# A change to a kernel

A Trainium2 kernel in raw Bass for eight cores. Each change is traced through the code before it is run; then its result is given, and at the end why.

## The inputs

From the reference program:

~~~python
D_MODEL = 1024
BATCH = 8
SEQ = 4096
DEPTH = 1
MEM_LEN = 256
N_MLSTM_HEADS = 4
MLSTM_HEAD_DIM = 128
MLSTM_WIDTH = N_MLSTM_HEADS * MLSTM_HEAD_DIM
CONV_WIDTH = 4
MLSTM_CHUNK = 128
N_DIFF_HEADS = 4
DIFF_QK_DIM = 64
DIFF_V_DIM = 2 * DIFF_QK_DIM
DIFF_WIDTH = N_DIFF_HEADS * DIFF_V_DIM
Q_BLOCK = 128
N_MEM_HEADS = 4
MEM_HEAD_DIM = 128
MEM_WIDTH = N_MEM_HEADS * MEM_HEAD_DIM
MIX_WIDTH = MLSTM_WIDTH + DIFF_WIDTH + MEM_WIDTH
IN_WIDTHS = (MLSTM_WIDTH, MLSTM_WIDTH, MLSTM_WIDTH,
             2 * N_DIFF_HEADS * DIFF_QK_DIM, 2 * N_DIFF_HEADS * DIFF_QK_DIM, DIFF_WIDTH, DIFF_WIDTH,
             MEM_WIDTH, MEM_WIDTH)
IN_WIDTH = 4608
NORM_EPS = 1e-6
def setup_inputs(seed: int = 0) -> dict:
    key = jax.random.key(seed)
    ks = jax.random.split(key, 24)
    nrm = jax.random.normal
    f32 = jnp.float32
    H = N_MLSTM_HEADS
    b_i = 0.1 * nrm(ks[10], (DEPTH, H), f32)
    b_f = 3.0 + 3.0 * jax.random.uniform(ks[11], (DEPTH, H), f32)
    return {
        'x': nrm(ks[0], (BATCH, SEQ, D_MODEL), f32),
        'mem': nrm(ks[1], (BATCH, MEM_LEN, D_MODEL), f32),
        'norm_g': 1.0 + 0.02 * nrm(ks[2], (DEPTH, D_MODEL), f32),
        'w_in': nrm(ks[3], (DEPTH, D_MODEL, IN_WIDTH), f32) * D_MODEL ** -0.5,
        'conv_w': nrm(ks[4], (DEPTH, CONV_WIDTH, MLSTM_WIDTH), f32) * CONV_WIDTH ** -0.5,
        'conv_b': 0.01 * nrm(ks[5], (DEPTH, MLSTM_WIDTH), f32),
        'wq_m': nrm(ks[6], (DEPTH, H, MLSTM_HEAD_DIM, MLSTM_HEAD_DIM), f32) * MLSTM_HEAD_DIM ** -0.5,
        'wk_m': nrm(ks[7], (DEPTH, H, MLSTM_HEAD_DIM, MLSTM_HEAD_DIM), f32) * MLSTM_HEAD_DIM ** -0.5,
        'wv_m': nrm(ks[8], (DEPTH, H, MLSTM_HEAD_DIM, MLSTM_HEAD_DIM), f32) * MLSTM_HEAD_DIM ** -0.5,
        'w_if': nrm(ks[9], (DEPTH, 3 * MLSTM_WIDTH, 2 * H), f32) * (3 * MLSTM_WIDTH) ** -0.5,
        'b_if': jnp.concatenate([b_i, b_f], axis=-1),
        'mnorm_g': 1.0 + 0.02 * nrm(ks[12], (DEPTH, MLSTM_WIDTH), f32),
        'skip_m': 1.0 + 0.02 * nrm(ks[13], (DEPTH, MLSTM_WIDTH), f32),
        'lam_q1': 0.1 * nrm(ks[14], (DEPTH, DIFF_QK_DIM), f32),
        'lam_k1': 0.1 * nrm(ks[15], (DEPTH, DIFF_QK_DIM), f32),
        'lam_q2': 0.1 * nrm(ks[16], (DEPTH, DIFF_QK_DIM), f32),
        'lam_k2': 0.1 * nrm(ks[17], (DEPTH, DIFF_QK_DIM), f32),
        'dnorm_g': 1.0 + 0.02 * nrm(ks[18], (DEPTH, DIFF_WIDTH), f32),
        'mem_norm_g': 1.0 + 0.02 * nrm(ks[19], (DEPTH, D_MODEL), f32),
        'w_mem_kv': nrm(ks[20], (DEPTH, D_MODEL, 2 * MEM_WIDTH), f32) * D_MODEL ** -0.5,
        'w_out': nrm(ks[21], (DEPTH, MIX_WIDTH, D_MODEL), f32) * MIX_WIDTH ** -0.5,
        'final_g': 1.0 + 0.02 * nrm(ks[22], (D_MODEL,), f32),
    }
~~~

## The kernel

This version passes the check below. Parts that the changes do not touch are left out, as marked.

~~~python
import math
from contextlib import ExitStack
import numpy as np
import concourse.bass as bass
import concourse.mybir as mybir
from concourse.bass_utils import run_bass_kernel_spmd
F32 = mybir.dt.float32
BF16 = mybir.dt.bfloat16
AF = mybir.ActivationFunctionType
ALU = mybir.AluOpType
S_LEN = 4096
D = 1024
NT = 32
# ... lines 14 to 18 left out
def build_nc():
    nc = bass.Bass("TRN2", target_bir_lowering=False)
    def din(name, shape):
        return nc.dram_tensor(name, shape, F32, kind="ExternalInput").ap()
# ... lines 23 to 38 left out
    with ExitStack() as top:
        def sbuf(es, name, shape, dt):
            return es.enter_context(nc.sbuf_tensor(name, shape, dt))
        def sem(name):
            return top.enter_context(nc.semaphore(name))
        psw = top.enter_context(nc.psum_tensor("psw", [128, 4096], F32))
        ps = [psw[:, 512 * i:512 * (i + 1)] for i in range(8)]
        cstt = sbuf(top, "cstt", [128, 512], F32)
        ident, triu, m1c, ones_f = (cstt[:, 128 * i:128 * (i + 1)] for i in range(4))
# ... lines 48 to 67 left out
def norm_stage(nc, top, sbuf, sem, ps, cst_d, par_d, wkv_v, win_v, mem_d, x_d, cstt, part,
               mask_bf, ones_bf, ident_bf, kmT, vm1, hT, wm_bf):
    NTILE = 2 + NT
# ... lines 71 to 75 left out
    with ExitStack() as es, nc.Block() as block:
# ... lines 77 to 149 left out
        def _(pe):
            pe.wait_ge(n_const, 1)
            for k in range(NTILE):
                pe.wait_ge(n_xn, k + 1)
                for half in range(2):
                    if k >= 4:
                        pe.wait_ge(n_ev, 2 * (k - 4) + half + 1)
                    psb = ps[2 * (k % 4) + half][:].bitcast(BF16)
                    for j in range(4):
                        c = 4 * half + j
                        t = pe.transpose(out=psb[:, j * 128:(j + 1) * 128], in_=xnb[k % 3][:, c * 128:(c + 1) * 128],
                                         identity=ident_bf[:])
                    t.then_inc(n_tr, 1)
            pe.wait_ge(n_wkv, 128)
            for h in range(4):
                if h < 2:
                    pe.wait_ge(n_ev, 2 * 30 + h + 1)
                else:
                    pe.wait_ge(n_kmev, h - 1)
                for c in range(8):
                    m = pe.matmul(ps[4 + h % 2][:, 0:256], lhsT=wkv_bf[:, c, h * 128:(h + 1) * 128], rhs=memT[:, c, :],
                                  start=c == 0, stop=c == 7, skip_group_check=True)
                m.then_inc(n_km, 1)
            for mt in range(2):
                pe.wait_ge(n_ev, 2 * 31 + mt + 1)
                for c in range(8):
                    m = pe.matmul(ps[6 + mt][:], lhsT=memT[:, c, mt * 128:(mt + 1) * 128], rhs=wkv_bf[:, c, 512:1024],
                                  start=c == 0, stop=c == 7, skip_group_check=True)
                m.then_inc(n_vm, 1)
def mlstm_stage(nc, sbuf, sem, ps, psw, wqkv_d, wif_d, cstt, part, ident_bf, xmy, hT, wm_bf):
    ident, triu, m1c, ones_f = (cstt[:, 128 * i:128 * (i + 1)] for i in range(4))
    NR = 3
    CX = 4
    m_w, m_halo, m_init = sem("m_w"), sem("m_halo"), sem("m_init")
    m_rot = sem("m_rot")
    m_free = [sem("m_free%d" % i) for i in range(NR)]
    m_conv, m_xcv = sem("m_conv"), sem("m_xcv")
    m_wt, m_wtc, m_mg, m_mgc = sem("m_wt"), sem("m_wtc"), sem("m_mg"), sem("m_mgc")
    m_gate, m_gtok = sem("m_gate"), sem("m_gtok")
    g_v, g_a, g_p = sem("g_v"), sem("g_a"), sem("g_p")
    l_s, l_mask, l_ab, l_up = sem("l_s"), sem("l_mask"), sem("l_ab"), sem("l_up")
# ... lines 191 to 207 stand in the diff
    def freed(kind):
        return m_free[use[kind] % NR]
    def nth(kind):
        return use[kind] // NR + 1
    with ExitStack() as es, nc.Block() as block:
        wqkv = sbuf(es, "wqkv", [128, 3, 4, 128], BF16)
        wif_bf = sbuf(es, "wif_bf", [128, 12, 8], BF16)
        mg = sbuf(es, "mg", [128, 2, 4, 8], BF16)
        xcv = sbuf(es, "xcv", [128, 4, S_LEN], BF16)
        gsc = sbuf(es, "gsc", [128, 1536], F32)
        tgb = [gsc[:, 512 * i:512 * (i + 1)].rearrange("p (h d) -> p h d", d=128) for i in range(3)]
        rows = gsc[:, 0:896].rearrange("p (i t) -> p i t", t=128)
        gsp = gsc[:, 896:1152].rearrange("p (i t) -> p i t", t=128)
        Gtok = gsc[:, 1152:1408].rearrange("p (c g) -> p c g", g=8)
        GIr, GFr, LF, Fp, U_, W2_, TH_ = [rows[:, i, :] for i in range(7)]
        colsb = sbuf(es, "colsb", [128, 8], F32)
        rowt = sbuf(es, "rowt", [1, 4, 128], F32)
        Ebc = sbuf(es, "Ebc", [128, 128], F32)
        Wt = sbuf(es, "Wt", [128, 2, 128], F32)
        qTb = [wm_bf[:, 4 * i:4 * i + 4, 0:512] for i in range(2)]
        kTb = [sbuf(es, "kT%d" % i, [128, 4, 512], BF16) for i in range(2)]
        zsb = [sbuf(es, "zs%d" % i, [128, 4, 512], BF16) for i in range(2)]
        wT = kTb[0][:].rearrange("p h t -> p (h t)")[:, 0:1536].rearrange("p (i e) -> p i e", e=128)
        caccb = [zsb[0][:].rearrange("p h t -> p (h t)").bitcast(F32)[:, 512 * i:512 * (i + 1)] for i in range(2)]
        ktb = [sbuf(es, "kt%d" % i, [128, 4, 128], BF16) for i in range(2)]
        V2b = [sbuf(es, "V2_%d" % i, [128, 4, 129], BF16) for i in range(3)]
        sqkb = [sbuf(es, "sqk%d" % i, [128, 4, 128], BF16) for i in range(2)]
        Cn = sbuf(es, "Cn", [128, 4, 129], F32)
        Cnbb = [sbuf(es, "Cnb%d" % i, [128, 4, 129], BF16) for i in range(2)]
        hsb = [sbuf(es, "hs%d" % i, [128, 4, 128], F32) for i in range(3)]
        smb = [sbuf(es, "sm%d" % i, [128, 64], F32) for i in range(2)]
        mhalf = sbuf(es, "mhalf", [128, 4], F32)
        AB = [ps[4], ps[5]]
        UP = [ps[6], ps[7]]
        ABv = psw[:, 2048:3072].rearrange("p (h x) -> p h x", x=256)[:, :, 0:129]
        UPv = psw[:, 3072:4096].rearrange("p (h x) -> p h x", x=256)[:, :, 0:129]
        def col(i):
            return colsb[:, i:i + 1]
        def xcol(t0, n):
            return slice(CX + t0, CX + t0 + n)
        def tok(c):
            return slice(c * 128, (c + 1) * 128)
        def tin(c):
            return slice((c % 4) * 128, (c % 4 + 1) * 128)
        def den_of(c):
            return smb[c % 2][:, 0:4]
        def e2_of(c):
            return smb[c % 2][:, 4:8]
        def mv_of(c):
            return smb[c % 2][:, 48:56].rearrange("p (h t) -> p h t", t=2)
        def rstd_of(c):
            return smb[c % 2][:, 56:60]
        def nmr_of(c):
            return smb[c % 2][:, 60:64]
        @block.gpsimd
        def _(pool):
            for j in range(3):
                pool.dma_start(out=wqkv[:, j, :, :], in_=wqkv_d[j].rearrange("h d e -> d h e")).then_inc(m_w, 16)
            pool.dma_start(out=wif_bf[:], in_=wif_d.rearrange("(j p) g -> p j g", p=128)).then_inc(m_w, 16)
            pool.memset(xmy[:, :, 0:CX], 0.0).then_inc(m_halo, 1)
            pool.memset(mhalf[:], -0.5)
            pool.memset(Cn[:], 0.0)
            pool.memset(Cnbb[0][:], 0.0).then_inc(m_init, 1)
            def skip_x(c):
                pool.wait_ge(m_rot, use[("k", c)] + 1)
                pool.tensor_tensor(out=xcv[:, :, tok(c)], in0=xcv[:, :, tok(c)],
                                   in1=part[:, SK:SK + 4].unsqueeze(2).to_broadcast([128, 4, 128]), op=ALU.mult).then_inc(l_xs, 1)
            def weight_column(c):
                pool.wait_ge(g_v, 16)
                if c >= 3:
                    pool.wait_ge(l_ab, c - 2)
                pool.tensor_copy(out=V2b[c % 3][:, :, 128], in_=Wt[:, 0, 4 * c:4 * c + 4]).then_inc(l_wc, 1)
            def scale(c):
                pool.wait_ge(l_ag, 4 * c + 4)
                pool.wait_ge(l_den, 3 * c + 3)
                if c >= 2:
                    pool.wait_ge(l_ln, 4 * (c - 1))
                pool.tensor_tensor(out=rstd_of(c), in0=mv_of(c)[:, :, 1], in1=e2_of(c), op=ALU.add).then_inc(l_rstd, 1)
                pool.wait_ge(l_rstd, 2 * c + 1)
                pool.tensor_tensor(out=rstd_of(c), in0=rstd_of(c), in1=mhalf[:], op=ALU.pow).then_inc(l_rstd, 1)
# ... lines 288 to 294 stand in the diff
                weight_column(c)
            for c in range(NT):
                skip_x(c)
                if c < NT - 2:
                    weight_column(c + 2)
                if c >= 2:
                    gate_out(c - 2)
                scale(c)
            gate_out(NT - 2)
            gate_out(NT - 1)
        @block.tensor
        def _(pe):
            def take(kind):
                if nth(kind) > 1:
                    pe.wait_ge(freed(kind), nth(kind) - 1)
                return bank(kind)
            def ready(kind):
                pe.wait_ge(freed(kind), nth(kind))
            def project(kind, lhs, rhs):
                o = take(kind)
                for c in range(8):
                    m = pe.matmul(o[:], lhsT=lhs(c), rhs=rhs(c), start=c == 0, stop=c == 7, skip_group_check=True)
                m.then_inc(m_rot, 1)
            def front_block(b, h):
                cols = slice(b * 512, (b + 1) * 512)
                pe.wait_ge(m_xcv, 4 * b + h + 1)
                o = take(("q", 4 * b + h))
                pe.matmul(o[:], lhsT=wqkv[:, 0, h, :], rhs=xcv[:, h, cols], start=True, stop=True,
                          skip_group_check=True).then_inc(m_rot, 1)
# ... lines 324 to 334 stand in the diff
                        src = xcv[:, h, tok(c)] if j == 1 else xmy[:, h, xcol(c * 128, 128)]
                        m = pe.matmul(o[:, h * 128:(h + 1) * 128], lhsT=src, rhs=wqkv[:, j, h, :], start=True, stop=True,
                                      skip_group_check=True)
                    m.then_inc(m_rot, 1)
            def scores(c):
                if c % 4 == 0:
                    for h in range(4):
                        ready(("q", c + h))
# ... lines 343 to 356 stand in the diff
                    oc = slice((h % 2) * 256, (h % 2) * 256 + 129)
                    m = pe.matmul(UP[h // 2][:, oc], lhsT=ktb[c % 2][:, h, :], rhs=V2b[c % 3][:, h, :], start=h % 2 == 0,
# ... lines 359 to 364 stand in the diff
                    pe.wait_ge(l_hs, c)
                    pe.wait_ge(l_den, 3 * (c - 1) + 2)
                else:
                    pe.wait_ge(m_init, 1)
                for h in range(4):
                    oc = slice((h % 2) * 256, (h % 2) * 256 + 129)
                    pe.matmul(AB[h // 2][:, oc], lhsT=sqkb[c % 2][:, h, :], rhs=V2b[c % 3][:, h, :], start=h % 2 == 0,
                              stop=False, skip_group_check=True)
                    m = pe.matmul(AB[h // 2][:, oc], lhsT=qTb[(c // 4) % 2][:, h, tin(c)], rhs=Cnbb[c % 2][:, h, :],
# ... lines 374 to 384 stand in the diff
                t = pe.transpose(out=b[:, (i % 8) * 128:(i % 8 + 1) * 128], in_=wqkv[:, i // 4, i % 4, :], identity=ident_bf[:])
            t.then_inc(m_wt, 1)
            pe.wait_ge(m_wtc, 2)
            for h in range(4):
                pe.matmul(ps[5][:, h * 8:(h + 1) * 8], lhsT=wT[:, h, :], rhs=wif_bf[:, h, :], start=True, stop=False,
                          skip_group_check=True)
                pe.matmul(ps[5][:, h * 8:(h + 1) * 8], lhsT=wT[:, 4 + h, :], rhs=wif_bf[:, 4 + h, :], start=False, stop=True,
                          skip_group_check=True)
            for h in range(4):
                m = pe.matmul(ps[6][:, h * 8:(h + 1) * 8], lhsT=wT[:, 8 + h, :], rhs=wif_bf[:, 8 + h, :], start=True, stop=True,
                              skip_group_check=True)
            m.then_inc(m_mg, 1)
            def gates(b):
                ready(("xm", 4 * b + 3))
                ready(("xm", 4 * b + 2))
                ready(("xm", 4 * b + 1))
                pe.wait_ge(m_xcv, 4 * b + 4)
                if b == 0:
                    pe.wait_ge(m_mgc, 2)
                else:
                    pe.wait_ge(m_gtok, b)
                for tt in range(4):
                    t0 = b * 512 + tt * 128
                    for h in range(4):
                        pe.matmul(ps[3][:, tt * 8:(tt + 1) * 8], lhsT=xcv[:, h, t0:t0 + 128], rhs=mg[:, 0, h, :],
                                  start=h == 0, stop=False, skip_group_check=True)
                        m = pe.matmul(ps[3][:, tt * 8:(tt + 1) * 8], lhsT=xmy[:, h, xcol(t0, 128)], rhs=mg[:, 1, h, :],
                                      start=False, stop=h == 3, skip_group_check=True)
                m.then_inc(m_gate, 1)
            for b in range(NB):
                for h in range(4):
                    project(("xm", 4 * b + h), lambda c: wm_bf[:, c, h * 128:(h + 1) * 128],
                            lambda c: hT[:, c, b * 512:(b + 1) * 512])
                if b >= 1:
                    gates(b - 1)
            gates(NB - 1)
            pe.wait_ge(g_v, 1)
            pe.transpose(out=ps[4][:, 0:128], in_=gsp[:, 0, :], identity=ident)
            pe.transpose(out=ps[4][:, 128:256], in_=gsp[:, 1, :], identity=ident).then_inc(g_p, 1)
            for h in range(4):
                front_block(0, h)
            pe.wait_ge(g_v, 4)
            pe.matmul(ps[4][:, 256:257], lhsT=m1c, rhs=rows[:, 3, 127:128], start=True, stop=True,
                      skip_group_check=True).then_inc(g_p, 1)
            pe.wait_ge(g_v, 8)
            pe.matmul(ps[4][0:1, 384:512], lhsT=rows[:, 4, 127:128], rhs=ident, start=True, stop=True,
                      skip_group_check=True).then_inc(g_p, 1)
            pe.wait_ge(g_v, 13)
            pe.matmul(ps[4][:, 257:258], lhsT=rowt[:, 1, :], rhs=ones_f[0:1, 0:1], start=True, stop=True,
                      skip_group_check=True).then_inc(g_p, 1)
            pe.matmul(ps[5][:, 0:128], lhsT=ones_f[0:1, :], rhs=rowt[:, 3, :], start=True, stop=True,
                      skip_group_check=True).then_inc(g_p, 1)
            pe.wait_ge(g_a, 5)
# ... lines 438 to 457 stand in the diff
            def evac(kind, out, func=AF.Copy, scale=1.0):
                act.wait_ge(m_rot, use[kind] + 1)
                act.activation(out=out, in_=bank(kind)[:], func=func, scale=scale).then_inc(freed(kind), 1)
            def silu_conv(b, h):
                n = 4 * b + h
                act.wait_ge(m_conv, 3 * n + 3)
                act.activation(out=xcv[:, h, b * 512:(b + 1) * 512], in_=caccb[n % 2][:], func=AF.Silu).then_inc(m_xcv, 1)
            act.wait_ge(m_halo, 1)
            for b in range(NB):
                for h in range(4):
                    n = 4 * b + h
                    if n >= 2:
                        silu_conv((n - 2) // 4, (n - 2) % 4)
                    act.wait_ge(m_rot, use[("xm", n)] + 1)
                    act.copy(out=xmy[:, h, xcol(b * 512, 512)], in_=bank(("xm", n))[:])
                    if n >= 2:
                        act.wait_ge(m_xcv, n - 1)
                    act.activation(out=caccb[n % 2][:], in_=bank(("xm", n))[:], func=AF.Identity,
                                   scale=part[:, CONVW + 4 * h + 3:CONVW + 4 * h + 4],
                                   bias=part[:, CONVB + h:CONVB + h + 1]).then_inc(freed(("xm", n)), 1)
            silu_conv(NB - 1, 2)
            silu_conv(NB - 1, 3)
            def front_block(b, h):
                p = b % 2
                if b >= 2 and h == 0:
                    act.wait_ge(l_ab, 4 * (b - 2) + 4)
# ... lines 484 to 499 stand in the diff
            act.wait_ge(g_v, 3)
            act.activation(out=LF, in_=GFr, func=AF.Exp, bias=col(0), scale=-1.0).then_inc(g_a, 1)
            act.wait_ge(g_a, 1)
            act.activation(out=LF, in_=LF, func=AF.Ln, bias=1.0).then_inc(g_a, 1)
            act.wait_ge(g_p, 5)
            act.activation(out=Ebc[:], in_=ps[5][:, 0:128], func=AF.Exp).then_inc(g_a, 1)
            act.wait_ge(g_v, 15)
            act.activation(out=W2_, in_=GIr, func=AF.Exp, bias=col(3)).then_inc(g_a, 1)
            act.activation(out=TH_, in_=Fp, func=AF.Exp, bias=col(4)).then_inc(g_a, 1)
            def carry(c):
                act.wait_ge(l_ct, c)
                if c >= 2:
                    act.wait_ge(l_ab, c - 1)
                act.copy(out=Cnbb[c % 2][:], in_=Cn[:]).then_inc(l_cnb, 1)
            def norm(c):
                act.wait_ge(l_nmr, c + 1)
# ... lines 516 to 532 stand in the diff
            dve.wait_ge(m_wt, 1)
            dve.tensor_copy(out=wT[:, 0:8, :], in_=ps[3][:].bitcast(BF16).rearrange("p (i e) -> p i e", e=128)).then_inc(m_wtc, 1)
            dve.tensor_copy(out=wT[:, 8:12, :],
                            in_=ps[4][:].bitcast(BF16)[:, 0:512].rearrange("p (i e) -> p i e", e=128)).then_inc(m_wtc, 1)
            dve.wait_ge(m_mg, 1)
            dve.tensor_copy(out=mg[:, 0, :, :], in_=ps[5][:, 0:32].rearrange("p (h g) -> p h g", g=8)).then_inc(m_mgc, 1)
            dve.tensor_copy(out=mg[:, 1, :, :], in_=ps[6][:, 0:32].rearrange("p (h g) -> p h g", g=8)).then_inc(m_mgc, 1)
            def gate_rows(b):
                dve.wait_ge(m_gate, b + 1)
                dve.tensor_copy(out=Gtok[:, b * 4:(b + 1) * 4, :],
                                in_=ps[3][:, 0:32].rearrange("p (t g) -> p t g", g=8)).then_inc(m_gtok, 1)
            for b in range(NB):
                for h in range(4):
                    n = 4 * b + h
                    ca = caccb[n % 2]
                    dve.wait_ge(freed(("xm", n)), nth(("xm", n)))
                    for j in range(3):
                        if j >= 1:
                            dve.wait_ge(m_conv, 3 * n + j)
                        dve.scalar_tensor_tensor(out=ca[:], in0=xmy[:, h, xcol(b * 512 + j - 3, 512)],
                                                 scalar=part[:, CONVW + 4 * h + j:CONVW + 4 * h + j + 1], in1=ca[:],
                                                 op0=ALU.mult, op1=ALU.add).then_inc(m_conv, 1)
                if b >= 1:
                    gate_rows(b - 1)
            gate_rows(NB - 1)
            dve.wait_ge(m_gtok, NB)
            dve.tensor_copy(out=gsp[:, 0, :].rearrange("p (c h) -> p c h", h=4), in_=Gtok[:, :, 0:4])
            dve.tensor_copy(out=gsp[:, 1, :].rearrange("p (c h) -> p c h", h=4), in_=Gtok[:, :, 4:8]).then_inc(g_v, 1)
            dve.wait_ge(g_p, 1)
            dve.tensor_copy(out=rows[:, 0:2, :], in_=ps[4][:, 0:256].rearrange("p (a t) -> p a t", t=128)).then_inc(g_v, 1)
            dve.tensor_scalar(out=col(0), in0=part[:, BFC:BFC + 1], scalar1=-1.0, scalar2=None, op0=ALU.mult).then_inc(g_v, 1)
            dve.wait_ge(g_a, 2)
            dve.tensor_tensor_scan(out=Fp, data0=LF, data1=LF, initial=0.0, op0=ALU.add, op1=ALU.bypass).then_inc(g_v, 1)
            dve.wait_ge(g_p, 2)
            dve.tensor_copy(out=col(1), in_=ps[4][:, 256:257]).then_inc(g_v, 1)
            dve.wait_ge(g_v, 5)
            dve.tensor_scalar(out=Fp, in0=Fp, scalar1=col(1), scalar2=None, op0=ALU.add).then_inc(g_v, 1)
            dve.wait_ge(g_v, 6)
            dve.scalar_tensor_tensor(out=GIr, in0=GIr, scalar=part[:, BI:BI + 1], in1=Fp, op0=ALU.add, op1=ALU.add).then_inc(g_v, 1)
            dve.wait_ge(g_v, 7)
            dve.tensor_tensor_scan(out=U_, data0=GIr, data1=GIr, initial=0.0, op0=ALU.max, op1=ALU.bypass).then_inc(g_v, 1)
# ... lines 574 to 595 left out
            def values(c):
                kind = ("v", c)
                dve.wait_ge(m_rot, use[kind] + 1)
                if c >= 3:
                    dve.wait_ge(l_ab, c - 2)
                dve.tensor_tensor(out=V2b[c % 3][:, :, 0:128], in0=bank(kind)[:].rearrange("p (h d) -> p h d", d=128),
                                  in1=Wt[:, 0, 4 * c:4 * c + 4].unsqueeze(2).to_broadcast([128, 4, 128]),
                                  op=ALU.mult).then_inc(freed(kind), 1)
            def mask(c):
                dve.wait_ge(l_s, c + 1)
                if c >= 2:
                    dve.wait_ge(l_ab, c - 1)
                dve.tensor_tensor(out=sqkb[c % 2][:], in0=ps[3][:].rearrange("p (h d) -> p h d", d=128),
                                  in1=triu.unsqueeze(1).to_broadcast([128, 4, 128]), op=ALU.mult).then_inc(l_mask, 1)
            def state(c):
                dve.wait_ge(l_up, c + 1)
                if c >= 1:
                    dve.wait_ge(l_ct, c)
                    dve.wait_ge(l_cnb, c)
                upv = UPv
                dve.tensor_tensor(out=Cn[:], in0=Cn[:], in1=upv, op=ALU.add).then_inc(l_cadd, 1)
                if c + 1 < NT:
                    dve.wait_ge(l_cadd, c + 1)
                    dve.tensor_tensor(out=Cn[:], in0=Cn[:],
                                      in1=Ebc[:, 4 * c + 4:4 * c + 8].unsqueeze(2).to_broadcast([128, 4, 129]),
                                      op=ALU.mult).then_inc(l_ct, 1)
            def finish_stats(c):
                dve.wait_ge(l_rstd, 2 * c + 2)
                dve.scalar_tensor_tensor(out=nmr_of(c), in0=mv_of(c)[:, :, 0], scalar=-1.0, in1=rstd_of(c), op0=ALU.mult,
                                         op1=ALU.mult).then_inc(l_nmr, 1)
            def outputs(c):
                abv = ABv
                sm, hs = smb[c % 2], hsb[c % 3]
                dve.wait_ge(l_ab, c + 1)
                dve.wait_ge(freed(("o", c)), nth(("o", c)))
                if c >= 2:
                    dve.wait_ge(l_ln, 4 * (c - 2) + 4)
                if c >= 3:
                    dve.wait_ge(l_y, c - 2)
                dve.scalar_tensor_tensor(out=den_of(c), in0=abv[:, :, 128], scalar=-1.0, in1=Wt[:, 1, 4 * c:4 * c + 4], op0=ALU.mult,
                                         op1=ALU.max).then_inc(l_den, 1)
                dve.scalar_tensor_tensor(out=hs[:], in0=tgb[c % 3][:], scalar=1.0, in1=abv[:, :, 0:128], op0=ALU.add,
# ... lines 638 to 643 stand in the diff
                dve.wait_ge(l_den, 3 * c + 2)
                dve.scalar_tensor_tensor(out=e2_of(c), in0=den_of(c), scalar=4.0 * EPS, in1=den_of(c), op0=ALU.mult,
                                         op1=ALU.mult).then_inc(l_den, 1)
                dve.wait_ge(l_st, 4 * c + 4)
# ... lines 648 to 677 stand in the diff
    d_init, d_lam, d_lam_a = sem("d_init"), sem("d_lam"), sem("d_lam_a")
    d_rot, d_z = sem("d_rot"), sem("d_z")
    d_rfree = [sem("d_rfree%d" % i) for i in range(8)]
    d_qk, d_exp, d_mask, d_pv, d_oev = sem("d_qk"), sem("d_exp"), sem("d_mask"), sem("d_pv"), sem("d_oev")
    d_c, d_od, d_ss, d_pow, d_on, d_y = (sem("d_" + n) for n in ("c", "od", "ss", "pow", "on", "y"))
    LA, NP, NPRO, NQ = 2, 4, 12, 5
    STEPS = [(h, g, kb) for h in range(NH) for g in range(8) for kb in range(4 * g + 4)]
    NS = len(STEPS)
    START = [i for i, (h, g, kb) in enumerate(STEPS) if kb == 0]
    END = [i for i, (h, g, kb) in enumerate(STEPS) if kb == 4 * g + 3]
    NDIAG = [sum(kb >= 4 * g for h, g, kb in STEPS[:i]) for i in range(NS + 1)]
    JOBS = [(h, b, j) for h in range(NH) for b in range(NB) for j in range(4)]
    JOB_AT = {(9 * (i - NPRO)) // 2: i for i in range(NPRO, len(JOBS))}
    TURN = LA + 7
    TURN_AT = {e + TURN: n for n, e in enumerate(END)}
    LASTIT = NS + TURN + 2
    uses = [("job", i, (7, 0, 1, 2, 3)[i % 5]) for i in range(NPRO)]
    for s in range(LASTIT):
        if s in TURN_AT:
            uses.append(("turn", TURN_AT[s], 7))
        if s in JOB_AT:
            uses.append(("job", JOB_AT[s], 7))
    where = {(kind, i): (u, bank, sum(x[2] == bank for x in uses[:u])) for u, (kind, i, bank) in enumerate(uses)}
    def done(kind, i):
        return where[kind, i][0] + 1
    def bank(kind, i):
        return where[kind, i][1]
    def nth(kind, i):
        return where[kind, i][2] + 1
    def cut(s):
        h, g, kb = STEPS[s]
        return max(0, kb - 4 * g) * 128
    with ExitStack() as es, nc.Block() as block:
        lamt = sbuf(es, "lamt", [128, 8], F32)
        j64 = sbuf(es, "j64", [128, 64], F32)
        wdb = [sbuf(es, "wd%d" % i, [128, 4, 8, 128], BF16) for i in range(2)]
        qdb = [sbuf(es, "qd%d" % i, [128, 512], BF16) for i in range(NQ)]
        kdb = [sbuf(es, "kd%d" % i, [128, S_LEN], BF16) for i in range(2)]
        V1b = [sbuf(es, "V1_%d" % i, [128, 32, 129], BF16) for i in range(2)]
        ptb = [sbuf(es, "pt%d" % i, [128, 2, 512], BF16) for i in range(NP)]
# ... lines 718 to 722 left out
        smb = [sbuf(es, "dsm%d" % i, [128, 20], F32) for i in range(2)]
# ... lines 724 to 728 left out
        def rl1(n):
            return smb[n % 2][:, 0:4]
        def cf(n):
            return smb[n % 2][:, 4:8]
        def e2(n):
            return smb[n % 2][:, 8:12]
        def ss(n):
            return smb[n % 2][:, 12:16]
        def rstd(n):
            return smb[n % 2][:, 16:20]
# ... lines 739 to 757 left out
        def _(pe):
            def take(kind, i):
                if nth(kind, i) > 1:
                    pe.wait_ge(d_rfree[bank(kind, i)], nth(kind, i) - 1)
                return ps[bank(kind, i)]
            def ready(kind, i):
                pe.wait_ge(d_rfree[bank(kind, i)], nth(kind, i))
            def project(i):
# ... lines 766 to 769 left out
                o = take("job", i)
# ... lines 771 to 780 left out
            def scores(s):
                h, g, kb = STEPS[s]
                if s >= 2:
                    pe.wait_ge(d_exp, s - 1)
                else:
                    for b in (2 * s, 2 * s + 1):
                        pe.wait_ge(d_rfree[b], sum(u[2] == b for u in uses))
                if kb == 0:
                    for j in range(2):
                        ready("job", 32 * h + 4 * g + j)
                f = cut(s)
                for m in range(2):
                    r = slice(64 * m, 64 * m + 64)
                    x = pe.matmul(pair(s)[:, m, f:512], lhsT=kdb[h % 2][r, kb * 128:(kb + 1) * 128],
                                  rhs=qdb[(8 * h + g) % NQ][r, f:512], start=True, stop=True, skip_group_check=True)
                x.then_inc(d_qk, 1)
            def values(s):
# ... lines 798 to 803 left out
                if kb == 0:
                    ready("job", 32 * h + 4 * g + 2)
# ... lines 806 to 813 left out
            def turn(n):
                pe.wait_ge(d_on, 4 * n + 4)
                o = take("turn", n)[:].bitcast(BF16)
                for t in range(4):
                    x = pe.transpose(out=o[:, t * 128:(t + 1) * 128], in_=onb[n % 2][:, t, :], identity=ident_bf[:])
# ... lines 819 to 822 left out
            for s in range(LASTIT):
                if s < NS:
                    scores(s)
# ... lines 826 to 832 left out
        def _(act):
            act.wait_ge(d_lam, 2)
            act.activation(out=lamt[:, 2:4], in_=lamt[:, 0:2], func=AF.Exp).then_inc(d_lam_a, 1)
            def gate(i):
                if JOBS[i][2] == 3:
                    act.wait_ge(d_rot, done("job", i))
                    if i >= 4:
                        act.wait_ge(d_rfree[bank("job", i - 4)], nth("job", i - 4))
                    act.activation(out=tz[:], in_=ps[bank("job", i)][:], func=AF.Tanh, scale=0.5).then_inc(d_z, 1)
# ... lines 842 to 852 left out
        def _(dve):
# ... lines 854 to 865 left out
            def evacuate(i):
                h, b, j = JOBS[i]
                o, cols = ps[bank("job", i)], slice(b * 512, (b + 1) * 512)
                free = d_rfree[bank("job", i)]
# ... lines 870 to 930 left out
            def finish(n):
# ... lines 932 to 934 left out
                dve.scalar_tensor_tensor(out=ydT[:, h, cols], in0=ps[bank("turn", n)][:].bitcast(BF16)[:, 0:512],
                                         scalar=dgs[:, h:h + 1], in1=ydT[:, h, cols], op0=ALU.mult,
                                         op1=ALU.mult).then_inc(d_rfree[bank("turn", n)], 1)
# ... lines 938 to 960 left out
def cross_stage(nc, sbuf, sem, ps, psw, win_v, ident_bf, hT, kmT, vm1, ycT):
# ... lines 962 to 966 left out
    with ExitStack() as es, nc.Block() as block:
# ... lines 968 to 992 left out
        def _(pe):
# ... lines 994 to 1009 left out
            def scores(n):
                pe.wait_ge(c_qe, n + 1)
                if n >= 2:
                    pe.wait_ge(c_exp, 4 * (n - 1))
                for t in range(4):
                    m = pe.matmul(sc(n)[:, t, :], lhsT=qcb[n % 2][:, t * 128:(t + 1) * 128], rhs=kmT[:, n // NB, :], start=True,
                                  stop=True, skip_group_check=True)
                m.then_inc(c_s, 1)
            def turn(n):
# ... lines 1019 to 1022 left out
                for t in range(4):
                    for k in range(2):
                        m = pe.transpose(out=o[:, k, t * 128:(t + 1) * 128], in_=pb[n % 2][:, t, k * 128:(k + 1) * 128],
                                         identity=ident_bf[:])
# ... lines 1027 to 1035 left out
            for i in range(NU + 3):
                if 1 <= i <= NU:
                    scores(i - 1)
# ... lines 1039 to 1112 left out
def out_stage(nc, sbuf, sem, ps, wout_v, fg_d, x_d, out_d, hT, ymT, ydT, ycT):
# ... lines 1114 to 1119 left out
    with ExitStack() as es, nc.Block() as block:
# ... lines 1121 to 1134 left out
        def _(sp):
# ... lines 1136 to 1142 left out
            for i in range(NT):
                if i + PF < NT:
# ... lines 1145 to 1147 left out
            for i in range(NT - NXB, NT):
                sp.wait_ge(o_st[i % NXB], 16 * (i // NXB + 1))
        @block.tensor
        def _(pe):
            pe.wait_ge(o_w, 192)
            for i in range(NT):
# ... lines 1154 to 1162 left out
        def _(act):
            for i in range(NT):
# ... lines 1165 to 1173 left out
        def _(dve):
            dve.wait_ge(o_fg, 16)
            for i in range(NT):
# ... lines 1177 to 1236 left out
~~~

## The check

Each version is built for the chip and then run in the instruction-level simulator with its race detector on. The run must end, and the outputs must be finite and agree with the reference within bounds. A version can fail by a data race, a semaphore race, a deadlock, NaN or inf, wrong values, a read of memory that it has not written, or a refusal by the build. The simulator fills memory that was never written with NaN and refuses most reads of bytes that still belong to an earlier tile.

## Change 1, to the kernel above

~~~diff
--- before.py
+++ after.py
@@ -191,17 +191,16 @@
     l_cadd, l_ct, l_cnb, l_wc = sem("l_cadd"), sem("l_ct"), sem("l_cnb"), sem("l_wc")
     l_hs, l_st, l_ag, l_den, l_rstd, l_nmr = (sem("l_" + n) for n in ("hs", "st", "ag", "den", "rstd", "nmr"))
     l_ln, l_xs, l_y = sem("l_ln"), sem("l_xs"), sem("l_y")
+    l_yt, l_bk = sem("l_yt"), sem("l_bk")
     order = [("xm", 4 * b + h) for b in range(NB) for h in range(4)]
     order += [(n, h) for h in range(4) for n in ("q", "kf")]
-    order += [(n, c) for c in range(2) for n in ("z", "o", "k", "v")]
+    order += [(n, 4) for n in ("q", "kf")]
+    order += [(n, c) for c in range(2) for n in ("k", "v", "z", "o")]
     for c in range(NT):
-        if c < NT - 4:
-            order += [(n, c + 4) for n in ("q", "kf")]
+        if c < NT - 5:
+            order += [(n, c + 5) for n in ("q", "kf")]
         if c < NT - 2:
-            order += [(n, c + 2) for n in ("z", "o", "k", "v")]
-        if c >= 1:
-            order += [("y", c - 1)]
-    order += [("y", NT - 1)]
+            order += [(n, c + 2) for n in ("k", "v", "z", "o")]
     use = {kind: u for u, kind in enumerate(order)}
     def bank(kind):
         return ps[use[kind] % NR]
@@ -288,7 +287,7 @@
             def gate_out(c):
                 z = ("z", 4 * (c // 4) + 3)
                 pool.wait_ge(freed(z), nth(z))
-                pool.wait_ge(freed(("y", c)), nth(("y", c)))
+                pool.wait_ge(l_bk, c + 1)
                 pool.tensor_tensor(out=xmy[:, :, xcol(c * 128, 128)], in0=hsb[c % 3][:],
                                    in1=zsb[(c // 4) % 2][:, :, tin(c)], op=ALU.mult).then_inc(l_y, 1)
             for c in range(2):
@@ -324,11 +323,13 @@
                 o = take(("kf", 4 * b + h))
                 pe.matmul(o[:], lhsT=wqkv[:, 1, h, :], rhs=xcv[:, h, cols], start=True, stop=True,
                           skip_group_check=True).then_inc(m_rot, 1)
-            def front_chunk(c):
+            def front_gate(c):
                 b, g = c // 4, c % 4
                 project(("z", c), lambda d: wm_bf[:, d, 1024 + g * 128:1024 + (g + 1) * 128],
                         lambda d: hT[:, d, b * 512:(b + 1) * 512])
+            def front_out(c):
                 project(("o", c), lambda d: hT[:, d, tok(c)], lambda d: wm_bf[:, d, 512:1024])
+            def front_kv(c):
                 for n, j in (("k", 1), ("v", 2)):
                     o = take((n, c))
                     for h in range(4):
@@ -343,14 +344,14 @@
                         ready(("kf", c + h))
                 if c >= 1:
                     pe.wait_ge(l_mask, c)
+                if c >= 3:
+                    pe.wait_ge(l_bk, c - 2)
                 for h in range(4):
                     m = pe.matmul(ps[3][:, h * 128:(h + 1) * 128], lhsT=kTb[(c // 4) % 2][:, h, tin(c)],
                                   rhs=qTb[(c // 4) % 2][:, h, tin(c)], start=True, stop=True, skip_group_check=True)
                 m.then_inc(l_s, 1)
             def update(c):
                 ready(("k", c))
-                ready(("v", c))
-                pe.wait_ge(l_wc, c + 1)
                 if c >= 1:
                     pe.wait_ge(l_cadd, c)
                 for h in range(4):
@@ -359,6 +360,8 @@
                                   stop=True, skip_group_check=True)
                 m.then_inc(l_up, 1)
             def attend(c):
+                ready(("v", c))
+                pe.wait_ge(l_wc, c + 1)
                 pe.wait_ge(l_mask, c + 1)
                 if c >= 1:
                     pe.wait_ge(l_cnb, c)
@@ -374,11 +377,13 @@
                                   start=False, stop=True, skip_group_check=True)
                 m.then_inc(l_ab, 1)
             def back(c):
-                o = take(("y", c))
                 pe.wait_ge(l_ln, 4 * c + 4)
+                pe.wait_ge(l_mask, min(c + 3, NT))
+                if c >= 1:
+                    pe.wait_ge(l_bk, c)
                 for h in range(4):
-                    t = pe.transpose(out=o[:, h * 128:(h + 1) * 128], in_=hsb[c % 3][:, h, :], identity=ident)
-                t.then_inc(m_rot, 1)
+                    t = pe.transpose(out=ps[3][:, h * 128:(h + 1) * 128], in_=hsb[c % 3][:, h, :], identity=ident)
+                t.then_inc(l_yt, 1)
             pe.wait_ge(m_w, 64)
             for i in range(12):
                 b = ps[3 + i // 8][:].bitcast(BF16)
@@ -438,20 +443,26 @@
             for i in range(2):
                 t = pe.transpose(out=ps[6][:, 128 * i:128 * (i + 1)], in_=rows[:, 5 + i, :], identity=ident)
             t.then_inc(g_p, 1)
+            front_block(1, 0)
             for c in range(2):
-                front_chunk(c)
+                front_kv(c)
+                front_gate(c)
+                front_out(c)
             scores(0)
             for c in range(NT):
+                attend(c)
                 update(c)
-                if c < NT - 4:
-                    front_block(c // 4 + 1, c % 4)
                 if c + 1 < NT:
                     scores(c + 1)
+                if c < NT - 5:
+                    front_block((c + 5) // 4, (c + 5) % 4)
                 if c < NT - 2:
-                    front_chunk(c + 2)
-                attend(c)
+                    front_kv(c + 2)
+                    front_gate(c + 2)
                 if c >= 1:
                     back(c - 1)
+                if c < NT - 2:
+                    front_out(c + 2)
             back(NT - 1)
         @block.scalar
         def _(act):
@@ -484,16 +495,17 @@
                     act.wait_ge(l_s, 4 * (b - 2) + 4)
                 evac(("q", 4 * b + h), qTb[p][:, h, :])
                 evac(("kf", 4 * b + h), kTb[p][:, h, :])
-            def front_chunk(c):
+            def front_keys(c):
+                if c >= 2:
+                    act.wait_ge(l_up, c - 1)
+                evac(("k", c), ktb[c % 2][:].rearrange("p h d -> p (h d)"))
+            def front_gates(c):
                 if c >= 8 and c % 4 == 0:
                     act.wait_ge(l_y, c - 4)
                 evac(("z", c), zsb[(c // 4) % 2][:, c % 4, :], AF.Silu)
                 if c >= 3:
                     act.wait_ge(l_hs, c - 2)
                 evac(("o", c), tgb[c % 3][:].rearrange("p h d -> p (h d)"), AF.Tanh, 0.5)
-                if c >= 2:
-                    act.wait_ge(l_up, c - 1)
-                evac(("k", c), ktb[c % 2][:].rearrange("p h d -> p (h d)"))
             act.wait_ge(m_xcv, 4 * NB)
             for h in range(4):
                 front_block(0, h)
@@ -516,17 +528,21 @@
                 for h in range(4):
                     act.activation(out=hsb[c % 3][:, h, :], in_=hsb[c % 3][:, h, :], func=AF.Identity,
                                    scale=smb[c % 2][:, 56 + h:57 + h], bias=smb[c % 2][:, 60 + h:61 + h]).then_inc(l_ln, 1)
+            front_block(1, 0)
             for c in range(2):
-                front_chunk(c)
+                front_keys(c)
+                front_gates(c)
             for c in range(NT):
+                if c < NT - 5:
+                    front_block((c + 5) // 4, (c + 5) % 4)
+                if c < NT - 2:
+                    front_keys(c + 2)
+                if c >= 1:
+                    norm(c - 1)
                 if c + 1 < NT:
                     carry(c + 1)
-                if c < NT - 4:
-                    front_block(c // 4 + 1, c % 4)
                 if c < NT - 2:
-                    front_chunk(c + 2)
-                if c >= 1:
-                    norm(c - 1)
+                    front_gates(c + 2)
             norm(NT - 1)
         @block.vector
         def _(dve):
@@ -638,6 +654,8 @@
                                          op1=ALU.mult).then_inc(l_hs, 1)
                 dve.wait_ge(l_den, 3 * c + 1)
                 dve.tensor_tensor(out=den_of(c), in0=abv[:, :, 128], in1=den_of(c), op=ALU.max).then_inc(l_den, 1)
+            def moments(c):
+                sm, hs = smb[c % 2], hsb[c % 3]
                 dve.wait_ge(l_hs, c + 1)
                 for h in range(4):
                     dve.bn_stats(out=sm[:, 16 + 8 * h:16 + 8 * h + 6], in_=hs[:, h, :]).then_inc(l_st, 1)
@@ -648,30 +666,29 @@
                 for h in range(4):
                     dve.bn_aggr(out=mv_of(c)[:, h, :], in_=sm[:, 16 + 8 * h:16 + 8 * h + 6]).then_inc(l_ag, 1)
             def back(c):
-                kind = ("y", c)
-                dve.wait_ge(m_rot, use[kind] + 1)
+                dve.wait_ge(l_yt, c + 1)
                 dve.wait_ge(l_xs, c + 1)
                 for h in range(4):
-                    s = dve.scalar_tensor_tensor(out=hsb[c % 3][:, h, :], in0=bank(kind)[:, h * 128:(h + 1) * 128],
+                    s = dve.scalar_tensor_tensor(out=hsb[c % 3][:, h, :], in0=ps[3][:, h * 128:(h + 1) * 128],
                                                  scalar=part[:, MG + h:MG + h + 1], in1=xcv[:, h, tok(c)],
                                                  op0=ALU.mult, op1=ALU.add)
-                s.then_inc(freed(kind), 1)
+                s.then_inc(l_bk, 1)
             for c in range(2):
                 values(c)
             mask(0)
             for c in range(NT):
+                outputs(c)
+                if c >= 1:
+                    finish_stats(c - 1)
                 state(c)
-                if c >= 2:
-                    back(c - 2)
                 if c + 1 < NT:
                     mask(c + 1)
-                if c >= 1:
-                    finish_stats(c - 1)
                 if c < NT - 2:
                     values(c + 2)
-                outputs(c)
+                moments(c)
+                if c >= 1:
+                    back(c - 1)
             finish_stats(NT - 1)
-            back(NT - 2)
             back(NT - 1)
 def diff_stage(nc, sbuf, sem, ps, psw, win_v, part, mask_bf, ident_bf, hT, ydT):
     d_w = [[sem("d_w%d%s" % (i, n)) for n in "kqvz"] for i in range(2)]
~~~

### Trace

1. Hunks in order.
- Semaphores `l_yt`, `l_bk` are added. `order` gains ("q",4),("kf",4) before the chunks, prefetches q/kf by 5, orders chunks k,v,z,o, and drops "y".
- Pool `gate_out` waits `l_bk` instead of the y bank's free count.
- PE `front_chunk` splits into `front_gate`, `front_out`, `front_kv`.
- PE `scores` waits `l_bk`. The v and `l_wc` waits move from `update` to `attend`.
- PE `back` writes `ps[3]`, which the scores also use.
- PE main loop puts `attend` before `update` and moves the fronts.
- ACT `front_chunk` splits into `front_keys` and `front_gates`, and its loop is reordered.
- DVE splits `moments` from `outputs`, `back` reads `ps[3]`, and its loop is reordered.

2. Does the bank rotation match PE's issue order? PE issues q,kf for 0..3, then `front_block(1, 0)`, which is ("q",4),("kf",4). Then, for c=0,1, come k,v,z,o. Iteration c issues `front_block` (c+5), `front_kv`, `front_gate`, and later `front_out`, giving q,kf,k,v,z,o. `order` lists exactly that. `back` sits between z and o but no longer touches `m_rot` or a rotating bank. At c=26 the last q,kf pair is 31; from c=27 both lists are k,v,z,o. No name "y" remains in any printed user. The numbering holds.

3. Can two rotation freers confuse a count? `m_free` is raised by ACT, and by DVE for v. PE's `take` waits for nth-1 before reusing a bank, so increments on one bank arrive in use order. A wait for nth can only be met by its own use.

4. `ps[3]` now holds scores and y transposes. `scores(c+1)` in iteration c follows `back(c-2)` of iteration c-1.
- Scores overwriting y: `scores(3)`, in iteration 2, follows `back(0)` and waits `l_bk` 1, DVE's read of y(0). `scores(10)` waits 8, the read of y(7), the last y issued before it. `scores(2)` precedes every `back`, so its missing wait is harmless.
- y overwriting scores: `back(c)` follows `scores(c+2)` and waits `l_mask` c+3, so mask(c+2) has read. For c=30 and 31, min gives 32.
- y overwriting y: `l_bk` c closes it.
Only DVE reads the bank, and four 128-column fp32 blocks fill 2 KiB exactly. The Trainium skill's page on PSUM says `first_mm` clears bits over a whole bank, not data; nothing accumulates across matmuls here, so the mixture is harmless.

5. V2b after the swap. `values` and `weight_column` guard reuse with `l_ab`, which formerly followed `update`. Now `l_ab` c+1 says nothing about update(c), which still reads `V2b[c % 3]`. Is there another ordering?
- DVE: values(c+2) in iteration c overwrites what update(c-1) reads. It comes after state(c), which waited `l_up` c+1, so update(c) is complete. For values(3), state(1) waited `l_up` 2, covering update(0).
- Pool: weight_column(3) in Pool iteration 1 follows scale(0), which waited `l_ag` 4. Those increments come from moments(0), which DVE issues after state(0) waited `l_up` 1. The Trainium skill describes VectorE's queue as strict FIFO, so update(0) precedes. In general scale(c-1) waits `l_ag` 4c, after state(c-1), hence update(c-1).
Both are ordered transitively, although the visible wait is stale.

6. First reads of V2b: attend(c) waits for v(c) and `l_wc` c+1 before update(c) on the same PE queue. `l_wc` follows `g_v` 16. That also covers the old `ps[6]` transposes if, as the count suggests, DVE has read them by then; the lines around `g_v` 16 are left out. The chain `g_v` 16 → `l_wc` 1 → update(0) existed before and is still in place, one call earlier.

7. qTb/kTb with the earlier prefetch. ACT front_block(2,0) is now at iteration 3 and waits `l_ab` 4 and `l_s` 4. Is that circular? attend(3) opens PE iteration 3 and needs carry(3) (ACT iteration 2), mask(3) (DVE iteration 2), values(3) and outputs(2). None follows front_block(2,0). scores(4) needs blocks 4..7: 4 before the loop, 5,6,7 in iterations 0,1,2. In general c+5=4b makes the wait c+1, met by attend(c), which now leads the iteration.

8. Does `skip_x` damage xcv before q/kf read it? skip_x(4) waits for k(4), PE iteration 2. front_block(1,3) is issued in that iteration before `front_kv(4)`, and the skill has matmuls completing in program order. For the last block, block 31 and k(28) share iteration 26, in that order. Safe.

9. Other reuse.
- ktb: `front_keys(c)` waits `l_up` c-1, which is update(c-2).
- Cnbb: carry waits `l_ab` c-1, attend(c-2), its only reader. Cn: state(c) waits `l_cnb` c.
- AB: attend waits `l_hs` c and `l_den` 3(c-1)+2, both in `outputs`; `moments` does not read AB.
- hsb: `outputs` waits `l_y` c-2, which is gate_out(c-3). DVE `back` overwrites after `l_yt`, so the transposes have read.
- smb: finish_stats(c-1) now runs before moments(c), on the other parity; outputs(c-1) had waited norm(c-3). `e2_of` is still written after `l_den` 3c+2.
- tgb: waits `l_hs` c-2, outputs(c-3). Its aliasing of rows 5,6 is ordered, as o(1) follows those PE transposes on PE and ACT waits `m_rot`.

10. Deadlock in a middle iteration, c=10. PE does attend(10), update(10), scores(11), which needs `l_mask` 11 and `l_bk` 9, both from DVE iteration 9. front_block(15) takes banks freed earlier. k,v,z(12) need ACT's keys/blocks or earlier uses. back(9) needs `l_ln` 40 and `l_mask` 12.
ACT does front_block(15), keys(12) (`l_up` 11, update(10)), norm(9) (`l_nmr` 10), carry(11) (`l_ct` 11), then gates(12), whose o comes after back(9) and which also waits `l_y` 8, gate_out(7), Pool iteration 9.
DVE does outputs(10), finish_stats(9) (Pool scale(9)), state(10), mask(11), values(12), moments(10), back(9). mask(11) needs only scores(11), which does not wait for back(9). Pool iteration 9's gate_out(7) needs `l_bk` 8 and z(7). Nothing points backward.

11. Ends. At start, values(0) frees v(0) before k(1) reuses its bank, and ACT evacuates in the order PE writes. gate_out(0), at Pool iteration 2, needs z(3) from iteration 1; that is ahead of scale(2). At the close, back(30) needs mask(31), moments(31) leads to scale(31), finish_stats(31), norm(31), then PE back(31) with `l_bk` 31, then DVE back(31). All counts reach 32. No new buffer is added; two semaphores only.

12. Weighing: no fault was found. The riskiest access is `weight_column(c + 2)` writing V2b once update follows attend; `pool.wait_ge(l_ag, 4 * c + 4)` in the previous scale closes it through state's `dve.wait_ge(l_up, c + 1)`. Next is the shared `ps[3]`, closed by `pe.wait_ge(l_mask, min(c + 3, NT))` and `pe.wait_ge(l_bk, c - 2)`. The forecast is a pass.

Verdict before the run: it passes the check (chance of passing: 90 in 100).

### Result

The version passed the check. It also gave the right result on a Trainium2 chip.

## Why change 1 passed

A near version deadlocked:

~~~text
DeadlockException: Deadlock detected!
simulate(): machine quiescent with 5 timeline(s) still parked — deadlock:
  Core 0: PE waits for ACT, ACT waits for PE.
  Core 0: PE is stuck at I-2438 (EventSemaphore): m_free0 (Sem121) is 22 and must be >= 23. ACT I-4592 (Activation, kernel.py:469) would add 1, but comes 1 instruction after I-4591, where ACT is stuck; 52 more instructions would add to it.
  Core 0: ACT is stuck at I-4591 (EventSemaphore, just before kernel.py:469): m_rot (Sem120) is 66 and must be >= 67. PE I-2448 (Matmult, kernel.py:320) would add 1, but comes 10 instructions after I-2438, where PE is stuck; 157 more instructions would add to it.
[cut]
~~~

From that version to this one:

~~~diff
--- before.py
+++ after.py
@@ -195,8 +195,9 @@
     order = [("xm", 4 * b + h) for b in range(NB) for h in range(4)]
     order += [(n, h) for h in range(4) for n in ("q", "kf")]
+    order += [(n, 4) for n in ("q", "kf")]
     order += [(n, c) for c in range(2) for n in ("k", "v", "z", "o")]
     for c in range(NT):
-        if c < NT - 4:
-            order += [(n, c + 4) for n in ("q", "kf")]
+        if c < NT - 5:
+            order += [(n, c + 5) for n in ("q", "kf")]
         if c < NT - 2:
             order += [(n, c + 2) for n in ("k", "v", "z", "o")]
@@ -443,4 +444,5 @@
                 t = pe.transpose(out=ps[6][:, 128 * i:128 * (i + 1)], in_=rows[:, 5 + i, :], identity=ident)
             t.then_inc(g_p, 1)
+            front_block(1, 0)
             for c in range(2):
                 front_kv(c)
@@ -453,6 +455,6 @@
                 if c + 1 < NT:
                     scores(c + 1)
-                if c < NT - 4:
-                    front_block(c // 4 + 1, c % 4)
+                if c < NT - 5:
+                    front_block((c + 5) // 4, (c + 5) % 4)
                 if c < NT - 2:
                     front_kv(c + 2)
@@ -527,10 +529,11 @@
                     act.activation(out=hsb[c % 3][:, h, :], in_=hsb[c % 3][:, h, :], func=AF.Identity,
                                    scale=smb[c % 2][:, 56 + h:57 + h], bias=smb[c % 2][:, 60 + h:61 + h]).then_inc(l_ln, 1)
+            front_block(1, 0)
             for c in range(2):
                 front_keys(c)
                 front_gates(c)
             for c in range(NT):
-                if c < NT - 4:
-                    front_block(c // 4 + 1, c % 4)
+                if c < NT - 5:
+                    front_block((c + 5) // 4, (c + 5) % 4)
                 if c < NT - 2:
                     front_keys(c + 2)
~~~

Most exposed is the first chunk of each 512-token block. `scores(c)` with `c % 4 == 0` waits `ready(("q", c + h))` and the kf twin for all four heads, and PE now issues `scores(c + 1)` before its prefetch. The original loop issued `front_block(c // 4 + 1, c % 4)` before `scores(c + 1)`, which protected it.

In the near version, `scores(4)` in iteration 3 needs q(7), projected later in that same iteration. From its `order`, q(7) is use 66: bank 0, nth 66 // 3 + 1 = 23. Those are the message's numbers: PE stuck on `m_free0` 22 of 23, ACT's `evac` stuck on `m_rot` 66 of 67. The Matmult that would add it, I-2448, lies 10 instructions past PE's stuck I-2438.

This version issues `front_block(1, 0)` before the loop and `front_block((c + 5) // 4, (c + 5) % 4)` in it, so block 7 leaves in iteration 2 (use 62), ahead of `scores(4)`. In general `scores(4b)` runs in iteration 4b-1 and its last block in 4b-2. `order` and ACT shift alike, keeping bank numbers agreed. The rule comes from the code: an in-order queue cannot wait for work placed behind the wait. The chip also gave the right result.

The trace in hindsight. Step 7 decided it: "4 before the loop, 5,6,7 in iterations 0,1,2" is exactly what the near version lacked; step 2's use order supports it. Step 10 walked c=10, where `scores(11)` is not the first chunk of a block and has no such wait, so that walk would not have met this deadlock. Step 12 ranked the V2b reuse riskiest, not this.

Step 10, "mask(11) needs only scores(11)": mask(11) also waits `l_ab` 10, from attend(9), issued earlier, so no cycle follows. Step 11, "All counts reach 32": `l_ln` reaches 128; `l_yt`, `l_bk` and `l_mask` do reach 32.

Step 6 rests partly on left-out lines around `g_v` 16. The pass settles, for the simulator, the `ps[3]` sharing and the transitive V2b ordering of steps 4 and 5.

To carry over. When a consumer moves ahead of a prefetch on one in-order engine, find the first iteration in which it needs the last prefetched item and check that the item is issued earlier on that queue, with the bank order and the evacuating engine shifted alike.
